# A change to a kernel

A Trainium2 kernel in Tile. Each change is traced through the code before it is run; then its result is given, and at the end why.

## The inputs

From the reference program:

~~~python
D_MODEL = 1024
BATCH = 1
SEQ = 1024
DEPTH = 1
DEC_BATCH = 1
DEC_SEQ = 1024
PAST_LEN = 128
F_WIDTH = D_MODEL
F_GROUPS = 4
F_GROUP_DIM = F_WIDTH // F_GROUPS
H_WIDTH = D_MODEL
H_ORDER = 2
N_DIR = 2
SHORT_CONV = 3
FILT_EMB = 33
FILT_BANDS = (FILT_EMB - 1) // 2
FILT_HIDDEN = 64
N_BRANCH = 2
RMS_EPS = 1e-6
DECAY_TARGET = 1e-2
FAST_DECAY_PCT = 0.3
SLOW_DECAY_PCT = 1.5
PROJ_COLS = 2 * F_WIDTH + (H_ORDER + 1) * H_WIDTH + H_WIDTH + N_BRANCH * D_MODEL
kernel_name = "fourier_hyena_gated_encoder"
_drawn_inputs = setup_inputs
def setup_inputs(seed: int = 0) -> dict:
    key = jax.random.key(seed)
    ks = jax.random.split(key, 20)
    f32 = jnp.float32
    nrm = lambda k, shape, s: jax.random.normal(k, shape, f32) * s
    base_decay = jnp.abs(jnp.linspace(math.log(DECAY_TARGET) / FAST_DECAY_PCT,
                                      math.log(DECAY_TARGET) / SLOW_DECAY_PCT,
                                      H_WIDTH, dtype=f32))
    decay = jnp.broadcast_to(base_decay, (DEPTH, N_DIR, H_ORDER, H_WIDTH))
    decay = decay + nrm(ks[11], (DEPTH, N_DIR, H_ORDER, H_WIDTH), 0.1)
    return {
        "x_prompt": nrm(ks[0], (BATCH, SEQ, D_MODEL), 1.0),
        "x_sample": nrm(ks[1], (DEC_BATCH, DEC_SEQ, D_MODEL), 1.0),
        "g_pre": 1.0 + nrm(ks[2], (DEPTH, D_MODEL), 0.02),
        "w_in": nrm(ks[3], (DEPTH, D_MODEL, PROJ_COLS), D_MODEL ** -0.5),
        "w_short": nrm(ks[4], (DEPTH, SHORT_CONV, 3 * H_WIDTH), SHORT_CONV ** -0.5),
        "filt_w1": nrm(ks[5], (DEPTH, FILT_EMB, FILT_HIDDEN), FILT_EMB ** -0.5),
        "filt_b1": nrm(ks[6], (DEPTH, FILT_HIDDEN), 0.1),
        "filt_freq1": 1.0 + nrm(ks[7], (DEPTH, FILT_HIDDEN), 0.05),
        "filt_w2": nrm(ks[8], (DEPTH, FILT_HIDDEN, FILT_HIDDEN), FILT_HIDDEN ** -0.5),
        "filt_b2": nrm(ks[9], (DEPTH, FILT_HIDDEN), 0.1),
        "filt_freq2": 1.0 + nrm(ks[10], (DEPTH, FILT_HIDDEN), 0.05),
        "filt_w3": nrm(ks[12], (DEPTH, FILT_HIDDEN, N_DIR * H_ORDER * H_WIDTH),
                       FILT_HIDDEN ** -0.5),
        "filt_decay": decay,
        "hyena_d": nrm(ks[13], (DEPTH, H_ORDER, H_WIDTH), 0.1),
        "w_fourier_out": nrm(ks[14], (DEPTH, F_WIDTH, D_MODEL), F_WIDTH ** -0.5),
        "w_hyena_out": nrm(ks[15], (DEPTH, H_WIDTH, D_MODEL), H_WIDTH ** -0.5),
        "b_merge": nrm(ks[16], (DEPTH, N_BRANCH * D_MODEL), 0.01),
        "w_out": nrm(ks[17], (DEPTH, D_MODEL, D_MODEL), D_MODEL ** -0.5),
        "g_post": 1.0 + nrm(ks[18], (DEPTH, D_MODEL), 0.02),
    }
def setup_inputs(seed=0):
    import zlib
    import numpy as np
    out = dict(_drawn_inputs(seed))
    spreads = {}
    factors = {'w_short': 4.295,
     'filt_w1': 6.69,
     'filt_b1': 8.0,
     'filt_freq1': 8.0,
     'filt_w2': 6.327,
     'filt_b2': 8.0,
     'filt_freq2': 8.0,
     'filt_w3': 6.168,
     'filt_decay': 8.0,
     'hyena_d': 3.872,
     'w_hyena_out': 4.272,
     'b_merge': 8.0,
     'g_post': 12.266,
     'w_fourier_out': 3.627}
    for name, (base, spread) in spreads.items():
        noise = np.random.default_rng([zlib.crc32(name.encode()), seed]).standard_normal(out[name].shape)
        drawn = base * np.exp(spread * noise) if base else spread * noise
        out[name] = __import__('jax').numpy.asarray(drawn.astype(out[name].dtype))
    for name, factor in factors.items():
        out[name] = (out[name] * factor).astype(out[name].dtype)
    return out
~~~

## The kernel

This version passes the check below. Parts that the changes do not touch are left out, as marked.

~~~python
import math
import re
from contextlib import ExitStack, contextmanager
import numpy as np
import concourse.bass as bass
import concourse.tile as tile
from concourse import mybir
F32 = mybir.dt.float32
F32R = mybir.dt.float32r
I32 = mybir.dt.int32
AF = mybir.ActivationFunctionType
ALU = mybir.AluOpType
MUL, ADD, SUB = ALU.mult, ALU.add, ALU.subtract
P = 128
# ... lines 15 to 31 left out
def _tables():
# ... lines 33 to 35 left out
    th = np.zeros((P, 8, 6))
    for pi, (f1, hf) in enumerate(PAIRS):
# ... lines 38 to 55 left out
        if f1 in (0, 4):
            th[:, pi] = np.stack([ct, -st, -cm, -st, -ct2, st2], axis=1)
        else:
            th[:, pi] = np.stack([ct, -st, 0 * ct, 0 * ct, st, 0 * ct], axis=1)
# ... lines 60 to 63 left out
    t["c_th"] = th.astype(np.float32)
# ... lines 65 to 76 left out
    t["c_alt"] = ae.astype(np.float32).reshape(P, 2 * 86)
# ... lines 78 to 84 left out
    t["c_chan"] = _hl(np.concatenate([cg, sg, d0], axis=1))
# ... lines 86 to 90 left out
    t["c_chx"] = xs.astype(np.float32).reshape(P, 4 * P)
# ... lines 92 to 112 left out
    t["c_vec"] = v
# ... lines 114 to 131 left out
class K:
    def __init__(self, tc, a, dbg=None):
        self.tc, self.nc, self.a = tc, tc.nc, a
        self.dbg = dbg or {}
        self.behind = None
    def split(self, h, l, src, eng="pool", heng="act"):
        nc = self.nc
        if heng == "act":
            self.rounded = nc.scalar.copy(h, src)
        else:
            nc.vector.tensor_copy(h, src)
        self.left = self.sub(eng, l, src, h)
# ... lines 144 to 156 left out
    def setup(self, ctx):
        tc, nc, a = self.tc, self.nc, self.a
        self.cp = cp = ctx.enter_context(tc.tile_pool(name="cp", bufs=1))
        self.ps = ctx.enter_context(tc.tile_pool(name="ps", bufs=2, space=bass.MemoryType.PSUM))
        self.dr = ctx.enter_context(tc.tile_pool(name="dr", bufs=1, space=bass.MemoryType.DRAM))
        def ld(name, shape, src, eng=nc.sync):
            t = cp.tile(shape, F32, name=name)
            eng.dma_start(t, src)
# ... lines 165 to 167 left out
        self.vec = cp.tile([P, 14], F32, name="vec")
        self.th = cp.tile([P, 48], F32, name="th")
        self.wsh = cp.tile([P, 72], F32, name="wsh")
        self.bm = cp.tile([P, 16], F32, name="bm")
# ... lines 172 to 275 left out
    def norm(self, b, px, pf):
# ... lines 277 to 280 left out
        for m in range(8):
            x = px.tile([P, D], F32, tag="x", name=f"x{b}_{m}", bufs=3)
            with tc.issue_after(self.stored.ins):
# ... lines 284 to 297 left out
                x = px.tile([P, D], F32, tag="x", name=f"x0_{m}", bufs=3)
            self.nc.sync.dma_start(x, self.a["x0"][m * P:(m + 1) * P, :])
            self.xs[m] = x
    ORDER = (
        "sq01D sq00A sq02A sums00D sums01D sq03A norms0 cast00 lows00 sc001D sc002D sc003D cast01 sc000D trans000 "
        "lows01 sq10A sc012A sq11A trans001 sc013D sq12D sc010D evac000 warm1 trans010 evac001 fold000 trans011 "
        "fold001 phd sq13A sums11D sc011A norms1 evac010 evac011 sums10D high00 cast10 warm1 trans020 sc100A "
        "sc101D fold010 warm4 PA001 rest00 trans021 sc102D PA000 lows10 sc103A evac020 fold011 sums21D cast11 PB00 "
        "trans101 sums20D evac021 lows11 trans100 fold020 high01 PA010 fold021 rest01 cast20 evac100 evac101 "
        "high02 lows20 fold100 cast21 lows21 PA011 trans110 fold101 trans111 PB01 evac110 sc113D PA020 trans030 "
        "rest02 evac111 syA sc112D PA021 high10 sc111A fold110 sc110A sums31D trans031 fold111 PA101 PB02 evac030 "
        "trans121 evac031 high11 trans120 rest10 PA100 PB10 sums30D evac120 PA111 rest11 evac121 fold120 cast30 "
        "fold121 fold030 cast31 trans131 high12 PA110 fold031 trans130 evac130 rest12 PB11 evac131 PA120 PA121 "
        "lows30 high03 PB12 fold130 fold131 PA030 high13 lows31 PA131 PA031 PA130 rest03 rest13 PB13 PB03 ")
    def first_half(self, pw, W, fo, px, pf, later):
        nc, tc, a = self.nc, self.tc, self.a
        xs = self.xs = {}
        ss = px.tile([P, 8], F32, tag="ss", name="ss0")
        rs = self.rs = px.tile([P, 8], F32, tag="rs", name="rs0")
        low, root, sq4 = [px.tile([P, 8], F32, name=f"{n}0", bufs=1) for n in ("low", "root", "sqr")]
        fv, we, wo, tp, xg, eo = {}, {}, {}, {}, {}, {}
        pair = lambda t: t.rearrange("p (a b) -> p a b", a=2)
        ks = lambda kp: slice(2 * kp, 2 * kp + 2)
        def load_w(kp, j):
            if kp == 1:
                t = px.tile([P, D], F32, tag=("x", "eo")[j], name=f"wf1{j}", bufs=(3, 2)[j])
                w = t[:, 0:520].rearrange("p (a b c) -> p a b c", a=2, b=2)
            else:
                w = pw.tile([P, 2, 2, 130], F32, tag="wfv", name="wfv", bufs=2)
            fv[kp, j] = w
            k = 2 * kp + j
            nc.sync.dma_start(w.rearrange("p a b c -> p (a b c)"), a["w_fv"][k * P:(k + 1) * P, 0])
        def sums(kp, j, eng):
            if kp not in we:
                we[kp] = px.tile([P, 2, 260], F32, tag="dg", name="wes", bufs=1)
                wo[kp] = pf.tile([P, 2, 256], F32, tag=f"qp{1 - kp % 2}", name="wos", bufs=1)
            w = fv[kp, j]
            self.add(eng, pair(we[kp][:, j]), w[:, :, 0], w[:, :, 1])
            self.sub(eng, pair(wo[kp][:, j]), w[:, :, 0, 0:P], w[:, :, 1, 0:P])
            if kp % 2 == 0:
                load_w(kp // 2 + 2, j)
        def cast(kp, i):
            nc.scalar.copy(W[i][0][:, ks(kp)], (we, wo)[i][kp])
        def lows(kp, i):
            self.sub("dve", W[i][1][:, ks(kp)], (we, wo)[i][kp], W[i][0][:, ks(kp)])
        def square(h, j, eng):
            x, o = xs[self.ROWS[h][j]], ss[:, 4 * h + j:4 * h + j + 1]
            if eng == "act":
                nc.scalar.activation(scrap[0], x, AF.Square, accum_out=o)
            else:
                nc.vector.tensor_tensor_reduce(scrap[1], x, x, 1.0, 0.0, MUL, ADD, o)
        def norms(h):
            q = slice(4 * h, 4 * h + 4)
            nc.scalar.activation(root[:, q], ss[:, q], AF.Sqrt, bias=eps, scale=1.0 / D)
            nc.vector.tensor_scalar(low[:, q], ss[:, q], -0.5 / D, -0.5 * RMS_EPS, op0=MUL, op1=ADD)
            nc.vector.reciprocal(rs[:, q], root[:, q])
            self.mul("dve", sq4[:, q], rs[:, q], rs[:, q])
            self.mul("dve", sq4[:, q], sq4[:, q], low[:, q])
            self.stt("dve", rs[:, q], sq4[:, q], 1.5, rs[:, q], ADD, MUL)
        def scale(h, n, j, eng):
            x, r = xs[self.ROWS[h][j]][:, 512 * n:512 * n + 512], rs[:, 4 * h + j:4 * h + j + 1]
            if eng == "dve":
                nc.vector.tensor_scalar(x, x, r, None, op0=MUL)
            else:
                nc.scalar.mul(x, x, r)
        def trans(h, kp, j):
            k = 2 * kp + j
            t = tp[h, kp, j] = self.psum("T", 2, "tpx")
            for q, m in enumerate(sorted(self.ROWS[h])):
                nc.tensor.transpose(t[:, q * P:(q + 1) * P], xs[m][:, k * P:(k + 1) * P], self.ident)
        def evac(h, kp, j):
            if j == 0:
                xg[h, kp] = px.tile([P, 2, 514], F32, tag="xg", name=f"xg0_{h}{kp}", bufs=2)
                self.cleared = nc.gpsimd.memset(xg[h, kp][:, :, 512 + h:514], 0.0)
                if h:
                    nc.scalar.copy(xg[h, kp][:, :, 512:513], fo["r6"][:, ks(kp)].unsqueeze(2))
            t, k = xg[h, kp], 2 * kp + j
            nc.scalar.activation(t[:, j, 0:512], tp[h, kp, j], AF.Copy, scale=self.gpre[:, k:k + 1])
            d = self.d_x[0][k].rearrange("p (a b) -> p a b", b=256)
            self.stored = nc.sync.dma_start(d[:, 1:3] if h else d[:, 0::3], t[:, j, 0:512].rearrange("p (a b) -> p a b", a=2))
# ... lines 378 to 387 stand in the diff
                eo[h, kp] = px.tile([P, 2, 2, 2, P], F32, tag="eo", name="eo", bufs=2)
            fw = t[:, :, 0:256].rearrange("p k (a r) -> p k r a", r=2)
            bw = t[:, :, 512:256:-1].rearrange("p k (a r) -> p k r a", r=2)
            (self.sub if e else self.add)("dve", eo[h, kp][:, :, e], fw, bw)
        def part(n, h, kp):
            t = fo[("eh", "el")[n]][:, ks(kp), :, :, P * h:P * h + P]
            return t.rearrange("p k e r a -> p (k e r) a")
        def high(h, kp):
            nc.scalar.copy(part(0, h, kp), eo[h, kp].rearrange("p k e r a -> p (k e r) a"))
        def rest(h, kp):
            self.left = self.sub("dve", part(1, h, kp), eo[h, kp].rearrange("p k e r a -> p (k e r) a"), part(0, h, kp))
        at = lambda i, k, e, m: fo[("eh", "el")[i]][:, k, e, m // 2, P * (m % 2):P * (m % 2) + P]
        def first(h, kp, e):
            for k in (2 * kp, 2 * kp + 1):
                for m in (h, 2 + h):
                    for i in range(2):
                        self.mm(p[e, m], at(0, k, e, m), W[e][i][:, k], k + i == 0 and (e == 0 or m == h), False, e == 1)
        def last(h, kp):
            for e in range(2):
                for k in (2 * kp, 2 * kp + 1):
                    for m in (h, 2 + h):
                        self.mm(p[e, m], at(1, k, e, m), W[e][0][:, k], False, k == 7, e == 1)
        def sumsof(h):
            for m in (h, 2 + h):
                if (0, m) not in p:
                    p[0, m] = self.psum("mm", 4, "pfv0")[:, 0:260]
            t = self.psum("X", 2, "pfv1")
            for i in range(2):
                p[1, 2 * i + h] = t[:, 256 * i:256 * i + 256]
        def warm(n):
            for i in range(n):
# ... lines 419 to 424 stand in the diff
        self.load_rows(1, px, pf)
        layer = self.layer = self.hidden(0, px, pf)
        next(layer)
        for j in range(2):
            load_w(1, j)
        scrap = [fo[t][:, 7].rearrange("p a b c -> p (a b c)") for t in ("eh", "el")]
        p = {}
        idle = self.psum("X", 2, "warm")
        warm(WARM)
        sumsof(0)
        idle = p[0, 1] = self.psum("mm", 4, "pfv0")[:, 0:260]
        acts = {"sq": square, "norms": norms, "sc": scale, "sums": sums, "cast": cast, "lows": lows, "trans": trans,
                "evac": evac, "fold": fold, "high": high, "rest": rest, "PA": first, "PB": last, "warm": warm}
        engines = {"A": "act", "D": "dve", "P": "pool"}
        with self.in_order():
            nc.scalar.activation(root[:, 0:1], self.ones[:, 0:1], AF.Sqrt)
            for name, at_, eng in re.findall(r"([A-Za-z]+?)(\d*)([ADP]?)(?:\s|$)", self.ORDER):
                if name in ("phd", "sy"):
                    next(layer)
                    continue
                at_ = [int(at_)] if name == "warm" else [int(d) for d in at_]
                if name == "PA" and at_[0] and (1, 1) not in p:
                    sumsof(1)
                acts[name](*at_, *([engines[eng]] if eng else []))
            self.opened = self.left
            r5 = fo["r5"].unsqueeze(2).to_broadcast([P, 8, 2])
            self.split(fo["x5"][:, :, 0:33:32], fo["x5"][:, :, 2:35:32], r5, "dve", "act")
            made = self.operands(pf)
# ... lines 453 to 461 stand in the diff
        xt = px.tile([P, 8, P], F32, tag="x", name=f"xk{b}_{k}", bufs=3)
        loaded = nc.sync.dma_start(xt.rearrange("p m c -> p (m c)"), a["x1c"][k])
        xg = px.tile([P, L + 2], F32, tag="xg", name=f"xg{b}_{k}", bufs=2)
        nc.gpsimd.memset(xg[:, L:L + 2], 0.0)
        for n in range(2):
            tp = self.psum("mm", 4, "tpx")
            for q in range(4):
                m = 4 * n + q
                self.mm(tp[:, q * P:(q + 1) * P], xt[:, m], self.diag[:, m], True, True)
            s = slice(512 * n, 512 * n + 512)
            nc.scalar.activation(xg[:, s], tp, AF.Copy, scale=self.gpre[:, k:k + 1])
            nc.sync.dma_start(self.d_x[b][k][:, s], xg[:, s])
        eo = px.tile([P, 2, 2, 256], F32, tag="eo", name="eo", bufs=2)
        fw = xg[:, 0:512].rearrange("p (a r) -> p r a", r=2)
        bw = xg[:, 1024:512:-1].rearrange("p (a r) -> p r a", r=2)
        self.add("dve", eo[:, 0], fw, bw)
        self.sub("dve", eo[:, 1], fw, bw)
        self.split(fo["eh"][:, k], fo["el"][:, k], eo, "dve", "act")
        x5 = fo["x5"][:, k]
        hi = x5[:, b:b + 33:32]
        nc.scalar.copy(hi, xg[:, 512:513].to_broadcast([P, 2]))
        nc.scalar.activation(x5[:, 2 + b:35 + b:32], hi.bitcast(F32), AF.Identity, bias=xg[:, 512:513], scale=-1.0)
        return loaded
    def open_weights(self, pw):
        return [[pw.tile([P, 8, n], F32R, tag=f"{t}{i}", name=f"{t}{i}", bufs=1) for i in range(2)]
                for t, n in (("we", 260), ("wo", 256))]
# ... lines 488 to 500 stand in the diff
        return self.mm(out, L_[1], R_[0], False, stop)
    def pfv(self, p, e, m, k, W, fo):
        r, c0 = m // 2, P * (m % 2)
        self.mm3(p[:, :(260, 256)[e]], (fo["eh"][:, k, e, r, c0:c0 + P], fo["el"][:, k, e, r, c0:c0 + P]),
                 (W[e][0][:, k], W[e][1][:, k]), k == 0, k == 7)
    def operands(self, pf):
        return [[pf.tile([P, 4, n], F32R, tag=f"{t}{i}", name=f"{t}{i}", bufs=1) for i in range(2)]
                for t, n in (("ee", 260), ("oo", 256))]
    def keep(self, made, e, m, p):
        h, l = made[e]
        self.split(h[:, m], l[:, m], p[:, :(260, 256)[e]], "dve", "act")
    def fourier_half(self, b, half, W, fo, px, pf, made=None, begun={}):
        nc = self.nc
        WE, WO = W
        def pair(shape, tag, bufs=1):
            return [pf.tile(shape, F32R, tag=f"{tag}{i}", name=f"{tag}{i}", bufs=bufs) for i in range(2)]
        kept = (0, 2) if made else ()
        made = made or self.operands(pf)
        EE, OO = made
        for e in range(2):
            for m in range(4):
                p = begun.get((e, m))
                if p is None and m not in kept:
                    p = self.psum("mm", 4, f"pfv{e}")
                    for k in range(8):
                        self.pfv(p, e, m, k, W, fo)
                if m not in kept:
                    self.keep(made, e, m, p)
                if e == (b + half == 0):
                    if m == 0:
                        p5 = self.psum("mm", 4, "pfx")[0:36, :260]
                    for k in (2 * m, 2 * m + 1):
                        for i in range(2):
                            self.mm(p5, fo["x5"][:, k], WE[i][:, k], k + i == 0, k + i == 8)
        X5, XX, PX = fo["x5t"], fo["xx"], fo["px"]
        nc.scalar.copy(X5[0:36], p5)
        self.sub("dve", X5[32:36], p5[32:36], X5[32:36])
        EX = fo["ex"]
        for i in range(2):
            for g in range(2):
                nc.vector.tensor_copy(EX[i][:, :, g:g + 33:32], EE[i][:, :, 130 * g + P:130 * g + P + 2])
        for g in range(2):
            nc.vector.tensor_copy(XX[0:36, g:g + 33:32], X5[0:36, 130 * g + P:130 * g + P + 2])
        seq = fo["seq"].rearrange("p h (e m c) -> p h e m c", e=2, m=4)
        al = fo["alt"][:, b * 86:b * 86 + 86].unsqueeze(1).to_broadcast([P, 3, 86])
        def stage(np_, data, e, edge, out, tag):
            pe = self.psum(tag, 2, "pse")[0:np_, :258]
            po = self.psum(tag, 2, "pso")[0:np_, :258]
            for m in range(4):
                last = (edge is None and m == 1) or m == 3
                self.mm3(pe if m < 2 else po, data(m), (seq[:, 0, e, m], seq[:, 1, e, m]), m % 2 == 0, last)
                if m == 1 and edge is not None:
                    self.mm(pe.rearrange("p (a b) -> p a b", a=3), edge, al, False, True)
            ev = pf.tile([P, 258], F32, tag="sev", name="sev", bufs=1)[0:np_]
            st = pf.tile([P, 514], F32, tag="sst", name="sst", bufs=1)[0:np_]
            nc.scalar.copy(ev, pe)
            self.add("dve", st[:, 0:258], ev, po)
            if e == 0:
                self.sub("dve", st[:, 512:257:-1], ev[:, 0:255], po[:, 0:255])
            else:
                self.stt("dve", st[:, 512:257:-1], ev[:, 0:255], -1.0, po[:, 0:255])
            nc.vector.tensor_copy(st[:, 513:514], st[:, 0:1])
            if len(out) == 2:
                self.split(out[0], out[1], st, "dve", "act")
            else:
                nc.scalar.copy(out[0][0:34], st)
                self.sub("dve", out[0][32:34], st[32:34], out[0][32:34])
        ch, cx = fo["chan"], fo["chx"]
        vec = self.vec
        PP = []
        for g in range(2):
            cs = slice(130 * g, 130 * g + P)
            PP.append(pair([P, 514], "pp", 2))
            stage(P, lambda m: (EE[0][:, m, cs], EE[1][:, m, cs]), 0, X5[:, cs], PP[g], "TX"[g])
        stage(34, lambda m: (EX[0][:, m], EX[1][:, m]), 0, XX, [PX], "T")
        for g in range(2):
            Pp, Qp = PP[g], pair([P, 514], "qp")
            co = slice(P * g, P * g + P)
            stage(P, lambda m: (OO[0][:, m, co], OO[1][:, m, co]), 1, None, Qp, "XT"[g])
            A = pf.tile([P, 1026], F32, tag="fA", name="fA", bufs=1)
            B = pf.tile([P, 1026], F32, tag="fB", name="fB", bufs=1)
            gg = 2 * half + g
            for n in range(2):
                w = (258, 256)[n]
                ns = slice(258 * n, 258 * n + w)
                pr, qr = (Pp[0][:, ns], Pp[1][:, ns]), (Qp[0][:, ns], Qp[1][:, ns])
                pP = self.psum("X", 2, "pP")[:, :w]
                self.mm3(pP, (ch[:, 0, 0:P], ch[:, 1, 0:P]), pr, True, False)
                self.mm(pP, cx[:, 0, g, :], PX[:, ns], False, True)
                pQ = self.psum("X", 2, "pQ")[:, :w]
                self.mm3(pQ, (ch[:, 0, P:2 * P], ch[:, 1, P:2 * P]), qr, True, False)
                self.mm(pQ, ch[:, 0, 2 * P:3 * P], pr[0], False, False)
                self.mm(pQ, ch[:, 0, 2 * P:3 * P], pr[1], False, False)
                self.mm(pQ, cx[:, 1, g, :], PX[:, ns], False, True)
                Ps = pf.tile([P, 258], F32, tag="fPs", name="fPs", bufs=2)
                Pm = pf.tile([P, 258], F32, tag="fPm", name="fPm", bufs=1)
                nc.scalar.copy(Ps[:, :w], pP)
                scaled = nc.scalar.activation(Pm[:, :w], pP, AF.Copy, scale=vec[:, 11:12])
                t0 = 258 * n
                w = (258, 255)[n]
                r = slice(0, w)
                self.stt("dve", A[:, t0:t0 + w], pQ[:, r], vec[:, 10:11], Ps[:, r])
                self.add("dve", B[:, t0:t0 + w], pQ[:, r], Pm[:, r])
                w = (258, 254)[n]
                r = slice(0, w)
                self.stt("dve", A[:, 1024 - t0:1024 - t0 - w:-1], pQ[:, r], vec[:, 11:12], Ps[:, r])
                summed = self.stt("dve", B[:, 1024 - t0:1024 - t0 - w:-1], pQ[:, r], vec[:, 12:13], Pm[:, r])
            if (b, half, g) == (0, 1, 1):
                self.folded = [(self.d_fz[b][2 * gg + i], t[:, 0:1024]) for i, t in enumerate((A, B))]
                continue
            eng = nc.sync if (b, half, g) == (1, 1, 0) else nc.gpsimd
            eng.dma_start(self.d_fz[b][2 * gg], A[:, 0:1024])
            stored = eng.dma_start(self.d_fz[b][2 * gg + 1], B[:, 0:1024])
            if eng is nc.sync:
                self.fz_stored = stored
        if (b, half) == (1, 1):
            self.third = summed, scaled
    def phase_fourier(self):
        tc, nc, a = self.tc, self.nc, self.a
        with ExitStack() as es:
            self.open_mm(es, "psf")
            px = es.enter_context(tc.tile_pool(name="px", bufs=1, reuse_waits="tile"))
            pw = es.enter_context(tc.tile_pool(name="fw", bufs=1, reuse_waits="tile"))
            pe = es.enter_context(tc.tile_pool(name="fe", bufs=1, reuse_waits="tile"))
            pc = es.enter_context(tc.tile_pool(name="fc", bufs=1, reuse_waits="tile"))
            pf = es.enter_context(tc.tile_pool(name="ff", bufs=1, reuse_waits="tile"))
            fo = {}
            fo["x5"] = pc.tile([P, 8, 36], F32R, name="x5")
            for t in ("r5", "r6"):
                fo[t] = pc.tile([P, 8], F32, name=t)
            fo["x5t"] = pc.tile([P, 260], F32R, name="x5t")
            fo["xx"] = pc.tile([P, 34], F32R, name="xx")
            fo["px"] = pc.tile([P, 514], F32R, name="px")
            fo["ex"] = [pc.tile([P, 4, 34], F32R, name=f"ex{i}") for i in range(2)]
            fo["seq"] = pc.tile([P, 2, 8 * 258], F32R, name="seq")
            fo["alt"] = pc.tile([P, 2 * 86], F32R, name="alt")
            fo["chan"] = pc.tile([P, 2, 3 * P], F32R, name="chan")
            fo["chx"] = pc.tile([P, 2, 2, P], F32R, name="chx")
            for t in [fo[n] for n in ("x5", "x5t", "xx", "px")] + fo["ex"]:
                if len(t.shape) > 2:
                    t = t.rearrange("p a b -> p (a b)")
                nc.vector.tensor_scalar(t, self.ones[:, 0:1].to_broadcast(list(t.shape)), 0.0, None, op0=MUL)
# ... lines 643 to 652 stand in the diff
                made, begun = None, {}
                if b == 0:
                    W = self.open_weights(pw)
                    made, begun = self.first_half(pw, W, fo, px, pf, later)
                else:
                    with tc.issue_after(behind.ins):
                        self.norm(b, px, pf)
                    for k in range(8):
# ... lines 661 to 674 stand in the diff
                    if (b, half) == (1, 1):
                        list(self.hidden(1, px, pf))
    def butterfly(self, ws, xp, xm):
        nc = self.nc
        s = ws.tile([P, 2, 2, P], F32, tag="ez", name="bs", bufs=1)
        b02, b13 = [ws.tile([P, 8, P], F32, tag="b", name=n, bufs=2) for n in ("b02", "b13")]
        b0, b2, b1, b3 = b02[:, 0:4], b02[:, 4:8], b13[:, 0:4], b13[:, 4:8]
        out = {0: b0}
        def split(g, b):
            h = ws.tile([P, 4, P], F32R, tag="bh", name="bh", bufs=2)
            l = ws.tile([P, 4, P], F32R, tag="bl", name="bl", bufs=2)
            self.split(h, l, b, "dve", "act")
            out[g] = (h, l)
        self.sub("dve", b2[:, 0:2], xp[:, 0, 0:2], xp[:, 0, 2:4])
        self.sub("dve", b2[:, 2], xp[:, 1, 3], xp[:, 1, 1])
        self.sub("dve", b2[:, 3], xp[:, 1, 0], xp[:, 1, 2])
        self.add("dve", s, xp[:, :, 0:2], xp[:, :, 2:4])
        self.add("dve", b0[:, 0::2], s[:, :, 0], s[:, :, 1])
        self.sub("dve", b0[:, 1::2], s[:, :, 0], s[:, :, 1])
        if xm is xp:
            d, z = b2[:, 1:3], s
            dn, dp = (0, 7), (3, 4)
        else:
            z = ws.tile([P, 2, 2, P], F32, tag="y", name="bs2", bufs=1)
            self.add("dve", z[:, :, 1], xm[:, :, 1], xm[:, :, 3])
            self.sub("dve", z[:, :, 0], xm[:, :, 1], xm[:, :, 3])
            d = z[:, :, 0]
            dn, dp = (0, 3), (4, 7)
        nc = self.nc
        nc.scalar.mul(z[:, :, 0], d, C8)
        nc.scalar.mul(z[:, 0, 1], z[:, 0, 1], C8)
        nc.scalar.mul(z[:, 1, 1], z[:, 1, 1], -C8)
        split(2, b2)
        at = lambda i, j: b13[:, i:j + 1:j - i]
        o = 1 if xm is not xp else -1
        self.add("dve", at(*dn), xm[:, :, 0], z[:, :, 0])
        self.add("dve", at(1, 6), z[:, :, 1], xm[:, :, 2])
        self.sub("dve", at(*dp), xm[:, ::o, 0], z[:, ::o, 0])
        self.sub("dve", at(2, 5), z[:, ::-1, 1], xm[:, ::-1, 2])
        split(1, b1)
        split(3, b3)
        return out
    def forward(self, g, pairs, B, name):
        X = self.psum("X", 2, name).rearrange("p (h r c) -> p h r c", h=2, r=2)
        if g == 0:
            for i in range(2):
                for r in range(2):
                    o = (2 * i + r) * P
                    self.mm(X[:, i, r], self.cfw0[:, o:o + P], B[:, 2 * r + i], True, True)
            return X
        h, l = B
        cf = self.cfwd
        def tab(pr, k):
            o = (2 * (pr - 2) + k) * P
            return cf[:, 0, o:o + P], cf[:, 1, o:o + P]
        for i, pr in enumerate(pairs):
            self.mm3(X[:, i], tab(pr, 0), (h[:, 0:2], l[:, 0:2]), True, False)
            self.mm3(X[:, i], tab(pr, 1), (h[:, 2:4], l[:, 2:4]), False, True)
        return X
    def filter_rates(self, n, ct, ws, behind=None):
        nc, a = self.nc, self.a
        w3 = ws.tile([P, 256], F32, tag="w3", name="w3", bufs=1)
        nc.sync.dma_start(w3[0:64], a["filt_w3"][n, ct])
        nc.sync.dma_start(w3[64:128], a["filt_w3"][n, ct])
        dec = ws.tile([P, 256], F32, tag="dec", name="dec", bufs=1)
        nc.sync.dma_start(dec, a["filt_decay"][n, ct].partition_broadcast(P))
        with self.tc.issue_after(behind.ins) if behind else ExitStack():
            nc.scalar.activation(dec, dec, AF.Abs)
        return w3, dec
    def filter_taps(self, n, ct, rates, ws):
        nc, a = self.nc, self.a
        w3, dec = rates
        w3s = ws.tile([P, 4, 256], F32R, tag="t1", name="w3s", bufs=1)
        w3h, w3l = w3s[:, 0], w3s[:, 1]
        self.split(w3h, w3l, w3, "dve", "act")
        T = [ws.tile([P, 2, 2, 2, P], F32, tag="x", name=f"T{i}", bufs=4) for i in range(2)]
        acc = ws.tile([P, 2, 2, P], F32, tag="yl", name="acc", bufs=2)
        accf = acc.rearrange("p a d c -> p (a d c)")
        for m in range(4):
            ps = self.psum("T", 2, "pft")
            ex = ws.tile([P, 512], F32, tag="yh", name="ex", bufs=2)
            for i in range(2):
# ... lines 757 to 760 left out
                nc.scalar.activation(ex[:, s], dec, AF.Exp, scale=self.vec[:, q:q + 1])
# ... lines 762 to 776 left out
        self.stt("dve", T[0][:, 0, 1, 0], db, self.vec[:, 9:10], T[0][:, 0, 1, 0])
        nc.vector.tensor_scalar(T[1][:, 1, 0, 1], T[1][:, 1, 0, 1], self.vec[:, 8:9], None, op0=MUL)
        return T
    def filter_spectrum(self, n, ct, T, ws):
# ... lines 781 to 793 left out
        B = self.butterfly(ws, xp, xm)
        for g, pairs in GROUPS:
# ... lines 796 to 798 left out
            th = lambda j: self.th[:, 6 * pairs[0] + j:6 * pairs[0] + j + 1]
            if g:
                nc.scalar.activation(tmp, X, AF.Copy, scale=th(0))
                self.stt("dve", kt[:, 0:6:5], X[:, :, 1], th(1), tmp[:, :, 0])
                self.stt("dve", kt[:, 2], X[:, 1, 0], th(4), tmp[:, 1, 1])
                self.stt("dve", kt[:, 4], X[:, 0, 0], th(1), tmp[:, 0, 1], MUL, SUB)
                self.turned = nc.scalar.mul(kt[:, 1:4:2], kt[:, 0:4:2], -1.0)
            else:
                for i, pr in enumerate(pairs):
                    R, I = X[:, i, 0], X[:, i, 1]
                    th = lambda j: self.th[:, 6 * pr + j:6 * pr + j + 1]
                    nc.scalar.activation(tmp[:, i, 0], R, AF.Copy, scale=th(0))
                    nc.scalar.activation(tmp[:, i, 1], R, AF.Copy, scale=th(3))
                    self.stt("dve", kt[:, 2 * i], I, th(1), tmp[:, i, 0])
                    self.stt("dve", kt[:, 4 + i], I, th(2), tmp[:, i, 1])
                    if i == 0:
                        t2 = ws.tile([P, P], F32, tag="y", name="kt2", bufs=1)
                        nc.scalar.activation(t2, R, AF.Copy, scale=th(4))
                        self.stt("dve", kt[:, 1], I, th(5), t2)
# ... lines 818 to 839 left out
    def inproj(self, sec, mt, b=None):
        nc, a = self.nc, self.a
        ps = self.psum("mm", 2, "pin", L)
        for q in range(2):
# ... lines 844 to 859 left out
            with self.tc.issue_after(self.behind.ins) if q and self.behind else ExitStack():
# ... lines 861 to 866 left out
    def conv(self, sec, ct, ws, name, b):
# ... lines 868 to 870 left out
        w = lambda j: self.wsh[:, ((sec - 1) * 8 + ct) * 3 + j:((sec - 1) * 8 + ct) * 3 + j + 1]
# ... lines 872 to 889 left out
    def spill_first(self, jobs, ws, wide):
# ... lines 891 to 896 left out
        for q in range(2):
            for i, (sec, c) in enumerate(jobs):
# ... lines 899 to 910 left out
                with self.tc.issue_after(last.ins) if last else ExitStack():
# ... lines 912 to 944 left out
    def conv_back(self, n, ct, B, ws):
# ... lines 946 to 948 left out
        for g, pairs in GROUPS:
# ... lines 950 to 976 left out
            for r in range(2):
                for i, pr in enumerate(pairs):
                    w = (yh[:, i, r], yl[:, i, r])
                    o = IOFF[pr]
                    if r == 0:
                        out = T4[:, 0::3]
                        R = [ci[:, hl, o + P:o + 3 * P].rearrange("p (a b) -> p a b", a=2) for hl in range(2)]
                    else:
                        out = T4[:, 1:3]
                        R = [ci[:, hl, o:o + 2 * P].rearrange("p (a b) -> p a b", a=2) for hl in range(2)]
# ... lines 987 to 1017 left out
    def phase_main(self, nct=8, nb=NB, nf=16):
        tc, nc, a = self.tc, self.nc, self.a
        with ExitStack() as es:
# ... lines 1021 to 1024 left out
            with tc.issue_after(self.fz_stored.ins):
# ... lines 1026 to 1031 left out
            with tc.issue_after(self.third[0].ins), tc.issue_after(self.third[1].ins):
# ... lines 1033 to 1047 left out
            room = mi.tile([P, 2, INVW], F32, tag="cinv", name="sums", bufs=1).rearrange("p a b -> p (a b)")
# ... lines 1049 to 1069 left out
    def branches(self, nb, nct, ws, mi):
# ... lines 1071 to 1079 left out
        Z, X, G = {}, {}, {}
        def front(i):
            b, n, c = steps[i]
            src = self.conv(1, c, ws, "v", b) if n == 0 else Z.pop(c)
            return self.conv_front(src, ws)
# ... lines 1085 to 1099 left out
        def close(i):
            if i in G:
                sg, early = G.pop(i)
                for q in range(2):
                    s = slice(512 * q, 512 * q + 512)
                    if early:
                        with tc.issue_after(self.rounded.ins):
                            nc.scalar.activation(sg[q], sg[q], AF.Silu)
                    self.mul("dve", X[i][:, s], X[i][:, s], sg[q])
        B = front(0)
        self.behind = self.normed
        gates(0)
        self.behind = None
        for i, (b, n, c) in enumerate(steps):
# ... lines 1114 to 1121 left out
            B = nxt
            for _ in range({4: 1, 3: 1, 2: 2, 1: 2}.get(len(steps) - i, 0)):
                self.spill_first(units.pop(0), ws, len(steps) - i < 3)
            z = self.gate(n, c, y, X.pop(i))
            if self.due:
                mark = mi.tile([P, 1], F32R, tag="mark", name="mark", bufs=1)
                with tc.issue_after(nc.gpsimd.tensor_copy(mark, z[:, 0:1]).ins):
                    self.due.pop(0)()
# ... lines 1130 to 1135 left out
        with tc.issue_after(self.ended.ins):
# ... lines 1137 to 1145 left out
    def sums(self, s, r):
# ... lines 1147 to 1160 left out
    def weight_sums(self):
        nc, a = self.nc, self.a
        out = []
        def put(d, src, **how):
            out.append(lambda: nc.gpsimd.dma_start(d, src, **how))
        for n, w in enumerate(("w_fo", "w_ho")):
            v = a[w].rearrange("(j i) p (h c) -> i h p j c", i=2, h=2)
            d = self.d_s[n]
            load = lambda p, src, d=d: put(d[p], src)
            more = lambda p, src, d=d: put(d[p], src, accum_op=ADD)
# ... lines 1171 to 1184 left out
    def phase_tail(self):
# ... lines 1186 to 1192 left out
        with ExitStack() as es:
# ... lines 1194 to 1198 left out
            def prepare(nm, s, c):
# ... lines 1200 to 1209 left out
                def parts(n, pool, tags, src, bufs, eng="dve"):
                    h, l = [pool.tile([P, 4, P], F32R, tag=t, name=t, bufs=bufs) for t in tags]
                    self.split(flat(h), flat(l), src, eng, "act")
# ... lines 1213 to 1257 left out
            def opened(job):
# ... lines 1259 to 1287 left out
            R, W, blocks, G = {}, {}, {}, {}
# ... lines 1289 to 1325 left out
            def load_w(i):
# ... lines 1327 to 1329 left out
                W[2 * i] = h, l
                nc.sync.dma_start(flat(l).bitcast(F32), flat(self.d_s[n % 2][p][:, i % 2 * 2:i % 2 * 2 + 2]))
            def weight(i):
                h, l = W[2 * i]
                self.split(flat(h), flat(l), flat(l).bitcast(F32), "dve", "act")
                for j in range(2):
                    W[2 * i + j] = tri(h[:, j]), tri(l[:, j])
# ... lines 1337 to 1349 left out
            def open_g(s):
                nm, b = nets[s // 28]
                e = out_of(s)[0] + (8 if nm == "h" else 0)
                nc.scalar.activation(G[s], G[s], AF.Sigmoid, bias=self.bm[:, e:e + 1])
# ... lines 1354 to 1369 left out
            def product(s):
# ... lines 1371 to 1376 left out
                self.times(t, W[s], blocks[s // 4], p in (0, 1, 5))
# ... lines 1378 to 1409 left out
            Z = {}
# ... lines 1411 to 1445 left out
            def step(t):
                for v in sorted(x for x in todo if x <= t):
                    for f, args in todo.pop(v):
                        with tc.issue_after(newest(act)), tc.issue_after(newest(dve)), tc.issue_after(self.fetched.ins):
# ... lines 1450 to 1452 left out
            def pinned(f, *args):
                with tc.issue_after(newest(act)), tc.issue_after(newest(dve)):
                    f(*args)
            row = {}
            def open_rows(job, own=False):
                u, t = job
                b, half = u // 2, u % 2
                where = [512 * half + P * (t + j) for j in range(2)]
# ... lines 1461 to 1513 left out
            act, dve, sp = self.rounded.ins.engine, self.left.ins.engine, self.filled.ins.engine
            behind = lambda: tc.issue_after(newest(sp))
            preps = [prepare("g", *job) for job in self.OPEN]
            with tc.issue_after(self.filled.ins):
                next(preps[0])
            with behind():
                next(preps[1])
            for j, q in order:
                with behind():
                    load_t(rooms[q], 0, int(j[1]) - 1)
            with tc.issue_after(self.held.ins):
# ... lines 1525 to 1560 left out
            for i, job in enumerate(gates):
# ... lines 1562 to 1598 left out
                B = ahead_of()
                past = job, A, pa, pc, u
                if to:
                    A, pa, prep = B, opened(gates[i + 1]) if i else pas[1], more
                    if 2 <= i < 6:
                        r = [cell(xp, f"x1{2 * (i % 2) + j}", f"ws{j}") for j in range(2)]
                        with tc.issue_after(self.fetched.ins):
# ... lines 1606 to 1622 left out
            with tc.issue_after(self.copied.ins):
# ... lines 1624 to 1665 left out
def _arrange(inp):
# ... lines 1667 to 1677 left out
    o["w_fv"] = A(fv.reshape(D, 2, 520))
# ... lines 1679 to 1681 left out
    o["w_short"] = A(inp["w_short"][0].reshape(3, 24, P).transpose(2, 1, 0).reshape(P, 72))
    o["g_pre"] = A(inp["g_pre"][0].reshape(8, P).T)
    o["b_merge"] = A(inp["b_merge"][0].reshape(16, P).T)
# ... lines 1685 to 1726 left out
~~~

## The check

Each version is built for the chip and then run in the instruction-level simulator with its race detector on. The run must end, and the outputs must be finite and agree with the reference within bounds. A version can fail by a data race, a semaphore race, a deadlock, NaN or inf, wrong values, a read of memory that it has not written, or a refusal by the build. The simulator fills memory that was never written with NaN and refuses most reads of bytes that still belong to an earlier tile. Tile gives a tile its slot at its first write; tiles of one tag take their slots in the order in which the code first writes them, while other ready work may be reordered; a deadlock over slots is found when the kernel is built.

## Change 1, to the kernel above

~~~diff
--- before.py
+++ after.py
@@ -378,10 +378,9 @@
             if j == 0:
                 return
             nc.scalar.copy(fo["r5" if h else "r6"][:, ks(kp)].unsqueeze(2), t[:, :, 256:257])
-            if (h, kp) < (1, 2):
-                with tc.issue_after(self.cleared.ins):
-                    for t, src in later[4 * h + kp]:
-                        nc.gpsimd.dma_start(t, src)
+            with tc.issue_after(self.cleared.ins):
+                for t, src in later[4 * h + kp]:
+                    nc.gpsimd.dma_start(t, src)
         def fold(h, kp, e):
             t = xg[h, kp]
             if e == 0:
@@ -419,6 +418,7 @@
                 self.mm(idle[:, 0:P], self.ident, self.ident, True, True)
         eps = px.tile([P, 1], F32, name="eps", bufs=1)
         nc.gpsimd.memset(eps, RMS_EPS)
+        self.spare = eps
         self.load_rows(0, px, pf)
         for j in range(2):
             load_w(0, j)
@@ -453,9 +453,6 @@
             for e in range(2):
                 for m in (0, 2):
                     self.keep(made, e, m, p[e, m])
-        with tc.issue_after(self.opened.ins):
-            for t, src in later[6] + later[7]:
-                nc.gpsimd.dma_start(t, src)
         return made, {q: t for q, t in p.items() if q[1] % 2}
     def xtile(self, b, k, px, fo):
         nc, a = self.nc, self.a
@@ -488,13 +485,14 @@
     def weights(self, pw, W, half, k):
         nc, a = self.nc, self.a
         w = pw.tile([P, 2, 2, 130], F32, tag="wfv", name="wfv", bufs=2)
-        nc.sync.dma_start(w.rearrange("p a b c -> p (a b c)"), a["w_fv"][k * P:(k + 1) * P, half])
+        got = nc.sync.dma_start(w.rearrange("p a b c -> p (a b c)"), a["w_fv"][k * P:(k + 1) * P, half])
         we = pw.tile([P, 2, 130], F32, tag="wer", name="wer", bufs=2)
         wo = pw.tile([P, 2, 128], F32, tag="wor", name="wor", bufs=2)
         self.add("dve", we, w[:, :, 0], w[:, :, 1])
         self.sub("dve", wo, w[:, :, 0, 0:128], w[:, :, 1, 0:128])
         for r, t in ((we, W[0]), (wo, W[1])):
             self.split(t[0][:, k], t[1][:, k], r.rearrange("p a b -> p (a b)"), "dve", "act")
+        return got, we
     def mm3(self, out, L_, R_, start, stop):
         self.mm(out, L_[0], R_[0], start, False)
         self.mm(out, L_[0], R_[1], False, False)
@@ -643,10 +641,10 @@
             n = 4 * 258
             seq = [(fo["seq"][:, h, n * e:n * e + n], a["c_seq"][:, h, n * e:n * e + n])
                    for e in range(2) for h in range(2)]
-            later = [[], [], seq[0:1], seq[1:2], seq[2:3] + [(fo["alt"], a["c_alt"])], seq[3:4],
-                     [(fo["chan"], a["c_chan"]), (self.vec, a["c_vec"])],
-                     [(fo["chx"].rearrange("p a b c -> p (a b c)"), a["c_chx"]), (self.th, a["c_th"]),
-                      (self.wsh, a["w_short"]), (self.bm, a["b_merge"])]]
+            later = [[], [], seq[0:1], [], seq[1:2], [(fo["alt"], a["c_alt"])], [], []]
+            tables = [seq[2:4] + [(fo["chan"], a["c_chan"]), (self.vec, a["c_vec"]),
+                                  (fo["chx"].rearrange("p a b c -> p (a b c)"), a["c_chx"])],
+                      [(self.th, a["c_th"]), (self.wsh, a["w_short"]), (self.bm, a["b_merge"])]]
             for b in range(NB):
                 fo["eh"] = pe.tile([P, 8, 2, 2, 256], F32R, tag="eh", name="eh")
                 fo["el"] = pe.tile([P, 8, 2, 2, 256], F32R, tag="el", name="el")
@@ -661,14 +659,20 @@
                         loaded = self.xtile(b, k, px, fo)
                     with tc.issue_after(loaded.ins):
                         for d, t in self.folded:
-                            nc.gpsimd.dma_start(d, t)
+                            nc.sync.dma_start(d, t)
                     list(self.layer)
                 for half in ((0, 1), (1, 0))[b]:
                     if b + half not in (0, 2):
                         W = self.open_weights(pw)
                         with tc.issue_after(self.opened.ins) if b == 0 else ExitStack():
                             for k in range(8):
-                                self.weights(pw, W, half, k)
+                                got, sums = self.weights(pw, W, half, k)
+                                if b == 0 and k in (1, 3):
+                                    if k == 1:
+                                        self.stored = got
+                                    with tc.issue_after(nc.gpsimd.tensor_copy(self.spare, sums[:, 0, 0:1]).ins):
+                                        for t, src in tables[k // 2]:
+                                            nc.gpsimd.dma_start(t, src)
                         behind = self.rounded
                     self.fourier_half(b, half, W, fo, px, pf, made, begun)
                     made, begun = None, {}
~~~

### Trace

1. The diff, hunk by hunk.
 - `evac`: the guard `(h, kp) < (1, 2)` goes. The loop over `later[4 * h + kp]` now runs for every (h, kp), still under `issue_after(self.cleared.ins)`.
 - `first_half`: `self.spare = eps`, a [128,1] F32 tile of pool `px`, tag `eps`, bufs=1.
 - End of `first_half`: the gpsimd loads of `later[6] + later[7]` behind `self.opened` go.
 - `weights`: keeps the DMA as `got`, returns `got, we`.
 - `phase_fourier`: `later` has eight lists again with other contents; a new `tables` holds two lists.
 - b = 1 folded stores: queue moves from gpsimd to sync.
 - Weight loop, b == 0, k in (1, 3): `self.stored = got` at k = 1, a gpsimd `tensor_copy` of `sums[:, 0, 0:1]` into `self.spare`, and the table loads behind it.

2. Are all tables still loaded once? Before: `seq[0:1]`, `seq[1:2]`, `seq[2:3]` + alt, `seq[3:4]`, chan + vec, chx + th + wsh + bm. After: `later` holds seq 0 at index 2, seq 1 at index 4, alt at index 5. `tables[0]` holds seq 2, seq 3, chan, vec, chx; `tables[1]` holds th, wsh, bm. Nothing is dropped or doubled. Indices: h = 1, kp = 3 gives 4 + 3 = 7, and `later` has 8 entries, with 6 and 7 empty. An empty loop under `issue_after` traces no instruction. In ORDER every `evacNNN` with last digit 1 occurs once: 001, 011, 021, 031, 101, 111, 121, 131. So indices 2, 4 and 5 run at 020/021, 100/101, 110/111. That closes.

3. When does the weight loop with b == 0 run? For b = 0 the halves are (0, 1). half = 0: b + half = 0, in (0, 2), so skipped. half = 1: sum 1, so `open_weights` and the loop run. For b = 1 the halves are (1, 0): sum 2 is skipped, sum 1 runs with b = 1, so no tables. The tables are therefore traced after `self.fourier_half(0, 0, ...)` has been traced.

4. What does `fourier_half(0, 0)` read? `stage` reads `seq[:, 0, e, m]` and `seq[:, 1, e, m]`. The view is `"p h (e m c) -> p h e m c"` with e=2, m=4, so each e spans 4·258 = 1032 columns, and the list order is `for e in range(2) for h in range(2)`. Entry 0 is e=0,h=0; entry 1 is e=0,h=1; entry 2 is e=1,h=0; entry 3 is e=1,h=1. The e=1 stage, `stage(P, lambda m: (OO[0]...), 1, None, Qp, ...)`, reads entries 2 and 3. The channel products read `ch`, `cx` and `vec[:, 10:13]`. In the new program order these reads, for b=0, half=0, stand before the DMAs that write them. Does the call sequence really put them there?

5. The loop body is `for half in (0, 1)`: at half 0 the condition is false, then `self.fourier_half(b, half, W, fo, px, pf, made, begun)` runs at the same indentation as the `if`. So it runs at half 0 before the loop comes to half 1. Tile derives RAW from the order of tracing: a read traced before a write becomes a WAR edge, and the later write waits for the earlier read. The reads of entries 2 and 3, chan, chx and vec at half 0 would then find memory that nothing wrote.

6. Is there another writer? `fo["seq"]`, `fo["chan"]` and `fo["chx"]` are created in `phase_fourier`; the zeroing loop covers only `x5`, `x5t`, `xx`, `px` and `ex`. `vec` is made in `setup`, where lines 172 to 275 are left out; the pre-change kernel loads `vec` through `later[6]`. For chan and seq no earlier writer can exist, since the tiles are created in `phase_fourier`. Between their creation and the first read only the `later` loads write them, as the diff shows the whole stretch from 643 to 652 except unchanged lines, and the pre-change lists show where the bytes came from.

7. Question: does the condition read differently, so that half 0 is not first? `((0, 1), (1, 0))[b]` with b = 0 yields (0, 1). `first_half` supplies `made, begun`, used by the first `fourier_half` call, that is half 0, which agrees with `kept = (0, 2) if made`. The `made, begun = None, {}` after the call agrees too. The half 0 call is first.

8. Inside that call: the P-stages for e = 0 read entries 0 and 1 and `alt`, all loaded in `evac`. The third stage, `stage(34, ...)`, is e = 0 too. Then at g = 0 `stage(P, ..., 1, None, Qp, "XT"[g])` issues `mm3(po or pe, data(m), (seq[:, 0, 1, m], seq[:, 1, 1, m]), ...)`. The moving operand is 258 columns of unwritten `seq`. With uninitialised SBUF holding NaN, this is the first bad read; whether it shows as a refused read or as NaN depends on the checker. The DMA to that region comes later in trace order and waits on this read as WAR.

9. Which symptom? Tile needs a tile written before it gets a slot, but `seq` and `alt` already have theirs through entries 0 and 1. `chan` and `chx` are not written at all before their first reads, at `mm3(pP, (ch[:, 0, 0:P], ...))` for `chan` and at the `mm(pP, cx[:, 0, g, :], ...)` after it for `chx`. A read of a tile with no prior write has no slot at that point: "Tile gives a tile its slot at its first write". The kind is a read of memory never written, in either case.

10. The remaining places. `tensor_copy(self.spare, sums[:, 0, 0:1])` is gpsimd, SBUF to SBUF, [128,1] F32 on both sides: legal, as the Trainium skill's GPSIMD page lists `tensor_copy` and, of the memories, bars only PSUM. It writes `eps` after `norms` read it as bias; that is WAR, tracked by Tile. Later users of `eps` in left-out lines cannot be checked. `self.stored = got` gives `norm` a sync anchor; `norm` runs at b = 1, after it. `we` has bufs=2 and the copy reads it straight after `weights` returns, before two further tiles are traced. The folded stores on sync read A and B of (0, 1, 1), written before; Tile tracks the data. These close.

11. Forecast. The certain fault stands in steps 4 to 9: the first half's e = 1 stage and channel products read `seq` entries 2 and 3, `chan`, `chx` and `vec` before any load traced ahead of them. It does not depend on schedule, since the trace order fixes the dependence. The expected failure is a read of memory that was never written, met on the first run of `fourier_half(0, 0)`, with NaN as the less likely label.

Verdict before the run: it reads memory that it has not written, or goes out of bounds (chance of passing: 4 in 100).

### Result

The version read memory that it had not written, or went out of bounds.

~~~text
RuntimeError: Attempt to read data for sbuf tensor seq_327 (id: 22) accessed memory that's uninitialized
~~~

## Trying a fix

Steps 5 and 8 found it: `seq_327` is `fo["seq"]`, read in its e=1 part at half 0 before `tables[0]` loads it at half 1. The same slip covers `chan`, `chx` and `vec`. All five loads go into `later[6]` and `later[7]`, traced before that call.

~~~diff
--- before.py
+++ after.py
@@ -642,8 +642,9 @@
             seq = [(fo["seq"][:, h, n * e:n * e + n], a["c_seq"][:, h, n * e:n * e + n])
                    for e in range(2) for h in range(2)]
-            later = [[], [], seq[0:1], [], seq[1:2], [(fo["alt"], a["c_alt"])], [], []]
-            tables = [seq[2:4] + [(fo["chan"], a["c_chan"]), (self.vec, a["c_vec"]),
-                                  (fo["chx"].rearrange("p a b c -> p (a b c)"), a["c_chx"])],
-                      [(self.th, a["c_th"]), (self.wsh, a["w_short"]), (self.bm, a["b_merge"])]]
+            later = [[], [], seq[0:1], [], seq[1:2], [(fo["alt"], a["c_alt"])], seq[2:4],
+                     [(fo["chan"], a["c_chan"]), (self.vec, a["c_vec"]),
+                      (fo["chx"].rearrange("p a b c -> p (a b c)"), a["c_chx"])]]
+            tables = [[(self.th, a["c_th"])],
+                      [(self.wsh, a["w_short"]), (self.bm, a["b_merge"])]]
             for b in range(NB):
                 fo["eh"] = pe.tile([P, 8, 2, 2, 256], F32R, tag="eh", name="eh")
~~~

`evac121` and `evac131` now trace the five loads ahead of `fourier_half(0, 0)`, so its reads depend on them. The total stays eleven table loads. `th`, `wsh` and `bm` keep the new place at k = 1 and 3; no printed line reads them sooner. The risk left is the new ordering through `self.stored`, the Pool copy and the folded stores on sync, whose partners partly lie in left-out lines. Chance of passing: 83 in 100.

The patched version passed the check.

The run confirms that the read of unwritten memory is gone; the patched version was not run on a chip. It cures the fault, since the five loads are traced ahead of their readers. It gives up part of the change: those loads no longer follow the Pool copy in the second half's weights, where `th`, `wsh` and `bm` stay. The try is wrong on one place: change 1 loaded `th` at k = 3 with the other two, and the patch loads it at k = 1. The Pool copy, the new `self.stored` and the folded stores on sync were not tested singly.

## Why change 1 failed

Tile makes a read wait only for writes traced before it; a load traced later becomes a write that follows the read. Before the change, `later[4]` and `later[5]` loaded the e = 1 blocks in `evac`, and the end of `first_half` loaded the rest, all traced ahead of the first `fourier_half`. By the code a chip would be harmed too, since the matmuls would multiply whatever SBUF held; not run.

The trace in hindsight. The forecast was right. Step 4 decided it, with step 5 fixing the order of the halves; step 8 found the read.

Step 9 is right that `chan` and `chx` are not written before their first read, but this does not set the symptom: the e = 1 `stage` is traced ahead of `mm3(pP, ...)`, and the message names `seq`. Step 9 is false in one detail: `alt` does not have its slot "through entries 0 and 1" of `seq` but through its own load in `later[5]`. The result settles step 8's doubt between a refused read and NaN: the read was refused.

Step 6 leaned on left-out lines for `vec`; that stays open and was not needed. The chan and chx reads of step 11 are a second instance, as are those of vec if no left-out line writes it; the patched version closes them through `later[7]`.

To carry over. When a change moves a table's load to a later place in the code, trace the first loop trip that reads the table, conditions included, and check that the load is traced before it for every block read.
